# A change to a kernel

A Trainium2 kernel in Tile for eight cores. Each change is traced through the code before it is run; then its result is given, and at the end why.

## The inputs

From the reference program:

~~~python
D_MODEL = 1024
BATCH = 1
SEQ = 1024
DEPTH = 1
CHUNK = 64
Q_BLOCK = 128
A_HEADS = 8
A_HEAD_DIM = 64
A_WIDTH = A_HEADS * A_HEAD_DIM
IDX_HEADS = 4
IDX_DIM = 64
TOPK_MAX = 256
REL_BUCKETS = 32
REL_MAX_DIST = 128
SSM_GROUPS = 16
SSM_GROUP_CH = 16
SSM_WIDTH = SSM_GROUPS * SSM_GROUP_CH
SSM_STATE = 64
DT_MIN = 0.001
DT_MAX = 0.1
MEM_TOKENS = 256
MEM_HEADS = 4
MEM_HEAD_DIM = 64
MEM_WIDTH = MEM_HEADS * MEM_HEAD_DIM
N_BRANCHES = 3
FFN_DIM = 2816
NORM_EPS = 1e-6
IN_SPLITS = (A_WIDTH, A_HEAD_DIM, A_HEAD_DIM, IDX_HEADS * IDX_DIM, IDX_DIM, IDX_HEADS,
             SSM_WIDTH, MEM_WIDTH, N_BRANCHES * D_MODEL)
W_IN_COLS = (A_WIDTH + 2 * A_HEAD_DIM + IDX_HEADS * IDX_DIM + IDX_DIM + IDX_HEADS
             + SSM_WIDTH + MEM_WIDTH + N_BRANCHES * D_MODEL)
kernel_name = 'hybrid_dsa_s5_memory_macaron_block'
~~~

The reference program's inputs, by name, type and shape, before any split over the cores:

~~~text
x: bfloat16 [1, 1024, 1024]
mem: bfloat16 [1, 256, 1024]
ffn1_norm: bfloat16 [1, 1024]
ffn1_w_in: bfloat16 [1, 1024, 5632]
ffn1_w_out: bfloat16 [1, 2816, 1024]
mix_norm: bfloat16 [1, 1024]
w_in: bfloat16 [1, 1024, 4548]
a_q_gain: bfloat16 [1, 64]
a_k_gain: bfloat16 [1, 64]
rel_bias: bfloat16 [32, 8]
w_o_a: bfloat16 [1, 512, 1024]
ssm_lambda_re: bfloat16 [1, 16, 64]
ssm_lambda_im: bfloat16 [1, 16, 64]
ssm_log_dt: bfloat16 [1, 16]
ssm_b_re: bfloat16 [1, 16, 64, 16]
ssm_b_im: bfloat16 [1, 16, 64, 16]
ssm_c_re: bfloat16 [1, 16, 16, 64]
ssm_c_im: bfloat16 [1, 16, 16, 64]
ssm_d: bfloat16 [1, 256]
w_glu: bfloat16 [1, 256, 2048]
mem_norm: bfloat16 [1, 1024]
w_mem_kv: bfloat16 [1, 1024, 512]
m_q_gain: bfloat16 [1, 64]
m_k_gain: bfloat16 [1, 64]
w_o_m: bfloat16 [1, 256, 1024]
w_out: bfloat16 [1, 1024, 1024]
ffn2_norm: bfloat16 [1, 1024]
ffn2_w_in: bfloat16 [1, 1024, 5632]
ffn2_w_out: bfloat16 [1, 2816, 1024]
final_norm: bfloat16 [1, 1024]
~~~

## The kernel

This version passes the check below. Parts that the changes do not touch are left out, as marked.

~~~python
import contextlib
import numpy as np
import ml_dtypes
import concourse.bass as bass
from concourse import mybir
from concourse.libnrt import get_dma_mask_from_physical, logical_to_physical_core_id, PhysicalAddress
F32 = mybir.dt.float32
BF = mybir.dt.bfloat16
F16 = mybir.dt.float16
FR = mybir.dt.float32r
I32 = mybir.dt.int32
A = mybir.AluOpType
# ... lines 13 to 20 left out
NB = 12
# ... lines 22 to 82 left out
def kernel(tc, ins, outs, dbg=None):
    nc = tc.nc
    V, S, P, T, D = nc.vector, nc.scalar, nc.gpsimd, nc.tensor, nc.sync
# ... lines 86 to 88 left out
        if dbg is not None and name in dbg:
# ... lines 90 to 97 left out
    with es:
# ... lines 99 to 103 left out
        def big(name, dt=F32, n=1024):
            return pa.tile([128, n], dt, name=name, tag="A")
        def bank(name, dt=F32, n=512):
            return pb.tile([128, n], dt, name=name, tag="B")
        def bankc(name, dt=F32, n=512):
            return pc_.tile([128, n], dt, name=name, tag="C")
# ... lines 110 to 120 left out
        P.affine_select(out=idf[:], in_=idf[:], pattern=[[-1, 128]], compare_op=A.is_equal, fill=0.0,
                        base=0, channel_multiplier=1)
        jf = cp.tile([128, 128], F32, name="jf")
        P.memset(jf[:], 1.0)
        P.affine_select(out=jf[:], in_=jf[:], pattern=[[1, 128]], compare_op=A.is_equal, fill=0.0,
                        base=-127, channel_multiplier=1)
        idh = cp.tile([128, 128], F16, name="idh")
        V.tensor_copy(idh[:], idf[:])
        jh = cp.tile([128, 128], F16, name="jh")
# ... lines 130 to 142 left out
        def rbcast(pool, r, k, name, bk=bankc):
            dg = pool.tile([128, k, 128], F32, name=name + "_dg")
            for i in range(k):
                V.tensor_scalar(out=dg[:, i, :], in0=idf[:], scalar1=r[:, i:i + 1], scalar2=None, op0=A.mult)
            ps = bk(name + "_bp")
            T.matmul(ps[:, 0:k * 128], lhsT=ones[:], rhs=dg[:].rearrange("p a b -> p (a b)"), start=True, stop=True)
            rb = pool.tile([128, k * 128], F32, name=name + "_rb")
            S.copy(rb[:], ps[:, 0:k * 128])
            return rb
        def norm_T(pool, xt, gc, out, name, hook1, hook2, hook3, bank=bank, bk2=bankc):
            ss = pool.tile([128, 2], F32, name=name + "_ss")
            sq = pool.tile([128, 1024], BF, name=name + "_sq", tag="sq1", bufs=2)
            S.activation(out=sq[:], in_=xt[:, 0, :], func=AF.Square, accum_out=ss[:, 0:1])
            sq = pool.tile([128, 1024], BF, name=name + "_sq", tag="sq1", bufs=2)
            V.scalar_tensor_tensor(out=sq[:], in0=xt[:, 1, :], scalar=1.0, in1=xt[:, 1, :], op0=A.mult,
                                   op1=A.mult, accum_out=ss[:, 1:2])
            r = rstd_of(ss[:], 1024, 2, name)
            tps = []
            for q in range(2):
                tp = bank(name + "_tp", BF, 1024)
                for k in range(4):
                    for a in range(2):
                        o = (k * 2 + a) * 128
                        T.transpose(tp[:, o:o + 128], xt[:, a, (q * 4 + k) * 128:(q * 4 + k) * 128 + 128], idb[:])
                tps.append(tp)
            hook1()
            rb = rbcast(pool, r, 2, name, bk2)
            hook2()
            for k in range(8):
                V.scalar_tensor_tensor(out=out[:, k, :], in0=tps[k // 4][:, (k % 4) * 256:(k % 4) * 256 + 256],
                                       scalar=gc[:, k:k + 1], in1=rb[:], op0=A.mult, op1=A.mult)
                if k == 0:
                    hook3()
        def norm_rows(pool, x, grow, out, name):
            ss = pool.tile([128, 2], F32, name=name + "_ss")
            sq = pool.tile([128, 1024], BF, name=name + "_sq", tag="p", bufs=2)
            xg = pool.tile([128, 1024], F32, name=name + "_xg", tag="W", bufs=3)
            tps = []
            for q in range(2):
                sl = slice(q * 512, q * 512 + 512)
                S.activation(out=sq[:, sl], in_=x[:, sl], func=AF.Square, accum_out=ss[:, q:q + 1])
                V.tensor_tensor(out=xg[:, sl], in0=x[:, sl], in1=grow[:, sl], op=A.mult)
                tp = bank(name + "_tp")
                for k in range(4):
                    T.transpose(tp[:, k * 128:k * 128 + 128], xg[:, (q * 4 + k) * 128:(q * 4 + k) * 128 + 128], idf[:])
                tps.append(tp)
            v = pool.tile([128, 2], F32, name=name + "_v")
            V.tensor_scalar(out=v[:, 0:1], in0=ss[:, 0:1], scalar1=1.0 / 1024, scalar2=EPS, op0=A.mult, op1=A.add)
            V.scalar_tensor_tensor(out=v[:, 1:2], in0=ss[:, 1:2], scalar=1.0 / 1024, in1=v[:, 0:1], op0=A.mult, op1=A.add)
            r = pool.tile([128, 1], F32, name=name + "_r")
            P.tensor_tensor(out=r[:], in0=v[:, 1:2], in1=mhalf[:, 0:1], op=A.pow)
            rb = rbcast(pool, r, 1, name)
            for q in range(2):
                V.tensor_tensor(out=out(q), in0=tps[q][:].rearrange("p (k c) -> p k c", k=4),
                                in1=rb[:].unsqueeze(1).to_broadcast([128, 4, 128]), op=A.mult)
        snaps = []
        x1 = cp.tile([128, 1024], F32, name="x1")
        def ffn_load(jp, w_in, w_out, tag):
            w = 2 if jp < 5 else 1
            cw = 128 * w
            gch = chunk([128, 8, cw], tag + "g")
            D.dma_start(out=gch[:], in_=w_in[:, bass.ds(par * HID + jp * 256, cw)].rearrange("(k p) c -> p k c", p=128))
            uch = chunk([128, 8, cw], tag + "u")
            D.dma_start(out=uch[:], in_=w_in[:, bass.ds(par * HID + 2816 + jp * 256, cw)].rearrange("(k p) c -> p k c", p=128))
            och = chunk([128, w, 1024], tag + "o")
            D.dma_start(out=och[:], in_=w_out[jp * 256:jp * 256 + cw, :].rearrange("(a p) c -> p a c", p=128))
            return gch, uch, och
        def ffn2(halves, fpool, acc_own, acc_oth, chs):
            pss = {}
            def ups(j, hf):
                jp, a = j // 2, j % 2
                if hf == 0:
                    pss[j] = bank("f2ps")
                for (o, ch) in ((0, chs[jp][0]), (256, chs[jp][1])):
                    for k in range(8):
                        T.matmul(pss[j][:, o + hf * 128:o + hf * 128 + 128], lhsT=ch[:, k, a * 128:a * 128 + 128],
                                 rhs=halves[hf][:, k, :], start=(k == 0), stop=(k == 7))
            def downs(j):
                jp, a = j // 2, j % 2
                sl = fpool.tile([128, 256], F32, name="f2sl", tag="sl", bufs=3)
# ... lines 223 to 231 stand in the diff
            yield
            for jp in range(3, 6):
                chs.append(ffn_load(jp, w2, wo2, "f2"))
            for j in range(2):
                ups(j, 1)
                downs(j)
            for j in range(2, NJ):
                ups(j, 0)
                ups(j, 1)
                downs(j)
        def ffn1(h_t, fpool, acc_own, acc_oth, chs, chains, hook):
            wr = {}
            def conv(jp, q, i, e):
                ch = chs[jp][q]
                cf = ch[:].rearrange("p a b -> p (a b)")
                h = (1024 if jp < 5 else 512)
                r = wr[jp, q, i] = fpool.tile([128, h], FR, name="f1wr", tag="wr", bufs=11)
                (e.copy if e is S else e.tensor_copy)(r[:], cf[:, i * h:i * h + h])
            def slot():
                for c in list(chains):
                    if next(c, 0) is not None:
                        chains.remove(c)
            hids = {}
            def outs_mm(j):
                jp, a = j // 2, j % 2
                w = 2 if jp < 5 else 1
                per = 512 * w
                for (o, acc) in ((128, acc_oth), (0, acc_own)):
                    for n in range(2):
                        f = a * 1024 + n * 512
                        T.matmul(acc[:, n * 512:n * 512 + 512], lhsT=hids[j][:, o:o + 128],
                                 rhs=wr[jp, 2, f // per][:, f % per:f % per + 512], start=(j == 0), stop=(j == NJ - 1))
            for (q, i, e) in ((0, 0, S), (0, 1, S), (1, 0, S), (1, 1, V), (2, 0, P), (2, 1, V)):
                conv(0, q, i, e)
            hook()
            for j in range(NJ):
                jp, a = j // 2, j % 2
                cw = 256 if jp < 5 else 128
                ps = bank("f1ps")
                for (o, q) in ((0, 0), (256, 1)):
                    for k in range(8):
                        wt = wr[jp, q, k // 4][:, (k % 4) * cw:(k % 4) * cw + cw]
                        T.matmul(ps[:, o:o + 256], lhsT=wt[:, a * 128:a * 128 + 128], rhs=h_t[k], start=(k == 0), stop=(k == 7))
                slot()
                if jp < 5:
                    for (q, i, e) in (((0, 0, V), (0, 1, S), (1, 0, V)) if a == 0 else ((1, 1, V),)):
                        conv(jp + 1, q, i, e)
                sl = fpool.tile([128, 256], F32, name="f1sl", tag="sl", bufs=3)
                S.activation(out=sl[:], in_=ps[:, 0:256], func=AF.Silu)
                slot()
                hid = hids[j] = fpool.tile([128, 256], FR, name="f1hid", tag="hid", bufs=4)
                V.tensor_tensor(out=hid[:], in0=sl[:], in1=ps[:, 256:512], op=A.mult)
                if j > 0:
                    outs_mm(j - 1)
                if jp < 5 and a == 1:
                    conv(jp + 1, 2, 0, S)
                    conv(jp + 1, 2, 1, V)
                slot()
            while chains:
                slot()
            outs_mm(NJ - 1)
        pre = es.enter_context(tc.sbuf_pool(name="pre", bufs=1))
        with tc.sbuf_pool(name="f1", bufs=1) as fp:
            xb = fp.tile([128, 2, 1024], BF, name="xb")
            D.dma_start(out=xb[:, 0, :], in_=ins["x"][0, bass.ds(par * 128, 128), :])
            D.dma_start(out=xb[:, 1, :], in_=ins["x"][0, bass.ds((1 - par) * 128, 128), :])
            graw = fp.tile([32, 128], BF, name="graw")
            for i, n in enumerate(("ffn1_norm", "mix_norm", "mem_norm", "ffn2_norm")):
                D.dma_start(out=graw[i * 8:i * 8 + 8, :], in_=ins[n][0].rearrange("(k p) -> k p", p=128))
            K, part_a, part_b, part_c, part_d = _prep_first(tc, ins, pre, fp, bankc, pid, idf)
            gcol = pre.tile([128, 32], F32, name="gcol")
            def hook1():
                gps = bankc("gps", BF, 32)
                T.transpose(gps[:], graw[:], idb[0:32, 0:32])
                V.tensor_copy(gcol[:], gps[:])
                part_a()
            hT = fp.tile([128, 8, 256], FR, name="hT1")
            norm_T(fp, xb, gcol[:, 0:8], hT, "n1", hook1, part_b, part_c)
            acc_own = big("acc_own")
            acc_oth = big("acc_oth")
            chs = [ffn_load(0, w1, wo1, "f1")]
            K["gcol"], K["mhalf"] = gcol, mhalf
            K["more"] = lambda jp: chs.append(ffn_load(jp, w1, wo1, "f1"))
            a0, a1 = _prep(tc, ins, pre, fp, bankc, pid, idf, idh, rstd_of, fscr, K)
            chs += [ffn_load(jp, w1, wo1, "f1") for jp in range(3, 6)]
            pr = fp.tile([128, 1024], F32, name="pr1")
            if True:
                ffn1([hT[:, k, :] for k in range(8)], fp, acc_own, acc_oth, chs, [a1, a0], part_d)
                po = fp.tile([128, 1024], F32, name="po1", tag="wr", bufs=11)
                V.tensor_copy(po[:, 0:512], acc_oth[:, 0:512])
                S.copy(po[:, 512:1024], acc_oth[:, 512:1024])
                _mem_kv(tc, ins, K, pre, fp, bank, chunk)
            K["mhalf"] = mhalf
            ms.close()
            K["gmix"] = gain_row("mix_norm", pre)
            g2r = gain_row("ffn2_norm", pre)
            _pair_exchange(tc, pr[:], po[:], "xa")
            x1a = fp.tile([128, 1024], F32, name="x1a", tag="wr", bufs=11)
            V.scalar_tensor_tensor(out=x1a[:], in0=acc_own[:], scalar=0.5, in1=xb[:, 0, :], op0=A.mult, op1=A.add)
            for n in range(2):
                sl = slice(n * 512, n * 512 + 512)
                V.scalar_tensor_tensor(out=x1[:, sl], in0=pr[:, sl], scalar=0.5, in1=x1a[:, sl], op0=A.mult, op1=A.add)
        dump("x1", x1[:])
        x2 = cp.tile([128, 1024], F32, name="x2")
        with tc.sbuf_pool(name="mid", bufs=1, reuse_waits="tile") as mp:
            E_ = mybir.EngineType
            with tc.manual_schedule(engines={E_.PE, E_.Activation, E_.DVE, E_.Pool}):
              _middle(tc, ins, dump, cp, mp, wp, big, bank, bankc, norm_rows, rbcast, gcol, chunk, gain_row, rstd_of, x1, x2, pid,
                    idf, jf, idh, jh, idb, win, fscr, K)
        dump("x2", x2[:])
        with tc.sbuf_pool(name="f2", bufs=1, reuse_waits="tile") as fp:
            gf = gain_row("final_norm", fp)
            h2a, h2b = fp.tile([128, 8, 128], F16, name="h2T"), fp.tile([128, 8, 128], F16, name="h2r")
# ... lines 345 to 359 stand in the diff
            x3, x3g = fp.tile([128, 1024], F32, name="x3"), fp.tile([128, 1024], F32, name="x3g")
            ss3, v3 = fp.tile([128, 2], F32, name="ss3"), fp.tile([128, 2], F32, name="v3")
            sq3 = fp.tile([128, 1024], BF, name="sq3")
            hs = [slice(0, 512), slice(512, 1024)]
            for n in range(2):
                V.scalar_tensor_tensor(out=x3[:, hs[n]], in0=pr[:, hs[n]], scalar=0.5, in1=x3a[:, hs[n]], op0=A.mult, op1=A.add)
                S.activation(out=sq3[:, hs[n]], in_=x3[:, hs[n]], func=AF.Square, accum_out=ss3[:, n:n + 1])
            V.tensor_scalar(out=v3[:, 0:1], in0=ss3[:, 0:1], scalar1=1.0 / 1024, scalar2=EPS, op0=A.mult, op1=A.add)
            V.scalar_tensor_tensor(out=v3[:, 1:2], in0=ss3[:, 1:2], scalar=1.0 / 1024, in1=v3[:, 0:1], op0=A.mult, op1=A.add)
            for n in range(2):
                V.tensor_tensor(out=x3g[:, hs[n]], in0=x3[:, hs[n]], in1=gf[:, hs[n]], op=A.mult)
            r3 = fp.tile([128, 1], F32, name="r3")
            P.tensor_tensor(out=r3[:], in0=v3[:, 1:2], in1=mhalf[:, 0:1], op=A.pow)
            ob = fp.tile([128, 1024], BF, name="ob")
            V.tensor_scalar(out=ob[:, hs[0]], in0=x3g[:, hs[0]], scalar1=r3[:, 0:1], scalar2=None, op0=A.mult)
            S.activation(out=ob[:, hs[1]], in_=x3g[:, hs[1]], func=AF.Copy, scale=r3[:, 0:1])
            every = fp.tile([128, 8, 1024], BF, name="every")
            _gather_root(tc, every, ob[:], "og")
            with tc.If(pid == 0):
                for r in (0,) + ORDER:
                    D.dma_start(out=outs[0][0, r * 128:r * 128 + 128, :], in_=(every[:, r, :] if r else ob[:]))
class _Prio:
    def __init__(self, tc, eng, at):
        self.tc, self.eng, self.at = tc, eng, at
    def __getattr__(self, name):
        f = getattr(self.eng, name)
        def call(*a, **k):
            with self.tc.high_priority(self.tc.tile_snap_priority() - self.at):
                return f(*a, **k)
        return call
def _prep_first(tc, ins, pre, tmp, bank, pid, idf):
    nc = tc.nc
    V, S, P, T, D = nc.vector, nc.scalar, nc.gpsimd, nc.tensor, nc.sync
    t = lambda shape, dt, name, **kw: pre.tile(shape, dt, name=name, **kw)
    u = lambda shape, dt, name, **kw: tmp.tile(shape, dt, name=name, **kw)
    sm = lambda name: t([128, 8], F32, name)
    k64 = lambda name: t([128, 8, 8], F32, name)
    prm, praw, pld = t([8, 3, 128], F32, "prm"), t([8, 3, 128], BF, "praw"), t([8, 2], BF, "pld")
    D.dma_start(out=praw[:, 0, :], in_=ins["ssm_lambda_re"][0].flatten().rearrange("(i q) -> i q", i=8))
    D.dma_start(out=praw[:, 1, :], in_=ins["ssm_lambda_im"][0].flatten().rearrange("(i q) -> i q", i=8))
    D.dma_start(out=pld[:], in_=ins["ssm_log_dt"][0].rearrange("(i q) -> i q", i=8))
    ctab = nc.inline_tensor(_core_tables(), name="core_tables")
    tab = t([128, 17], F32, "tab")
    D.dma_start(out=tab[:], in_=ctab[bass.ds(pid, 1), :, :].rearrange("a p f -> (a p) f"))
    pc = t([128, 3, 8], F32, "pc")
    lr, li = pc[:, 0, :], pc[:, 1, :]
    dt_, adt, th, mag = sm("dt"), sm("adt"), sm("th"), sm("mag")
    n1 = t([128, 128], F32, "n1")
    RP = [u([128, 512], F32, f"RP{i}") for i in range(2)]
    ca, cf, cs_, sn_, ci, cw = k64("ca"), k64("cf"), k64("ccs"), k64("csn"), t([128, 8, 8], I32, "ci"), k64("cw")
    nj = tab[:, 1:9].unsqueeze(1).to_broadcast([128, 8, 8])
    mj = tab[:, 9:17].unsqueeze(1).to_broadcast([128, 8, 8])
    e8 = lambda ap: ap.unsqueeze(2).to_broadcast([128, 8, 8])
    pps = []
    def part_a():
        V.tensor_copy(praw[:, 2, :].rearrange("p (a b) -> p a b", a=2), pld[:].unsqueeze(2).to_broadcast([8, 2, 64]))
        V.tensor_copy(prm[:], praw[:])
        pp = bank("pp")
        for i in range(3):
            T.transpose(pp[:, i * 8:i * 8 + 8], prm[:, i, :], idf[0:8, 0:8])
        pps.append(pp)
        P.iota(n1[:], pattern=[[1, 128]], base=1, channel_multiplier=0, allow_small_or_imprecise_dtypes=True)
    def part_b():
        V.tensor_copy(pc[:].rearrange("p a b -> p (a b)"), pps[0][:, 0:24])
        S.activation(out=dt_[:], in_=pc[:, 2, :], func=AF.Exp)
    def part_c():
        V.tensor_tensor(out=adt[:], in0=lr, in1=dt_[:], op=A.mult)
        V.scalar_tensor_tensor(out=th[:], in0=li, scalar=1.0 / TWO_PI, in1=dt_[:], op0=A.mult, op1=A.mult)
        y2s = []
        for i in range(2):
            y2 = u([128, 512], F32, "y2", tag="tA", bufs=3)
            P.tensor_tensor(out=y2[:].rearrange("p (k c) -> p k c", k=4), in0=adt[:, 4 * i:4 * i + 4].unsqueeze(2).to_broadcast([128, 4, 128]),
                            in1=n1[:].unsqueeze(1).to_broadcast([128, 4, 128]), op=A.mult)
            y2s.append(y2)
        K["y2s"] = y2s
        V.tensor_tensor(out=ca[:], in0=e8(adt[:]), in1=nj, op=A.mult)
    def part_d():
        S.activation(out=mag[:], in_=adt[:], func=AF.Exp)
        S.activation(out=cw[:], in_=ca[:], func=AF.Exp)
        for i in range(2):
            S.activation(out=RP[i][:], in_=K["y2s"][i][:], func=AF.Exp)
        V.tensor_tensor(out=cw[:], in0=cw[:], in1=mj, op=A.mult)
    K = dict(pc=pc, tab=tab, adt=adt, th=th, n1=n1, RP=RP, mag=mag, cw=cw, ca=ca, cf=cf, cs_=cs_, sn_=sn_, ci=ci, nj=nj, mj=mj)
    return K, part_a, part_b, part_c, part_d
def _prep(tc, ins, pre, tmp, bank, pid, idf, idh, rstd_of, fscr, K):
    nc = tc.nc
    V, S, P, T, D = nc.vector, nc.scalar, nc.gpsimd, nc.tensor, nc.sync
# ... lines 447 to 486 left out
    WR, WI = k64("WR"), k64("WI")
    COS, SIN = t([128, 1024], F32, "COS"), t([128, 1024], F32, "SIN")
    RCr, RSr = t([128, 1024], BF, "RCr"), t([128, 1024], BF, "RSr")
    BT = [t([128, 8, 128], FR, nm) for nm in ("BTr", "BTi")]
    Cr, Ci = t([128, 8, 32], F32, "cc_re"), t([128, 8, 32], F32, "cc_im")
    CrR, CiN, CiNf = t([128, 8, 32], BF, "CrR"), t([128, 8, 32], BF, "CiN"), t([128, 8, 32], F32, "CiNf")
    cmask, one, i8, pw = t([128, 1024], BF, "cmask"), t([128, 1], BF, "one"), t([128, 8], F32, "i8"), t([128, NB + 1], F32, "pw")
    hmT = u([128, 8, 256], F16, "hmT")
    K.update(f0=f0, fr=fr, fi=fi, WR=WR, WI=WI, COS=COS, SIN=SIN, RCr=RCr, RSr=RSr, BT=BT, Cr=Cr, Ci=Ci, CrR=CrR, CiN=CiN,
             CiNf=CiNf, cmask=cmask, one=one, i8=i8, pw=pw, hmT=hmT)
# ... lines 497 to 502 left out
        V.tensor_tensor(out=out, in0=in_, in1=tmpf, op=A.subtract)
    def scalars():
# ... lines 505 to 509 left out
        P.tensor_tensor(out=den[:], in0=lr, in1=lr, op=A.mult)
        P.tensor_tensor(out=d2[:], in0=li, in1=li, op=A.mult)
        P.tensor_tensor(out=den[:], in0=den[:], in1=d2[:], op=A.add)
        yield
        S.activation(out=sn[:], in_=f0[:], func=AF.Sin, scale=6.283185)
        S.activation(out=cs[:], in_=f1[:], func=AF.Sin, scale=6.283185)
        V.reciprocal(out=den[:], in_=den[:])
        V.tensor_tensor(out=ca[:], in0=e8(f0[:]), in1=nj, op=A.mult)
        frac(ca[:], ca[:], ci[:], cf[:], 0)
        yield
        S.activation(out=sn_[:], in_=ca[:], func=AF.Sin, scale=6.283185)
        P.tensor_tensor(out=ar[:], in0=mag[:], in1=cs[:], op=A.mult)
        P.tensor_tensor(out=ai[:], in0=mag[:], in1=sn[:], op=A.mult)
        P.tensor_scalar(out=am[:], in0=ar[:], scalar1=-1.0, scalar2=None, op0=A.add)
        P.tensor_tensor(out=fr[:], in0=am[:], in1=lr, op=A.mult)
        P.tensor_tensor(out=d2[:], in0=ai[:], in1=li, op=A.mult)
        P.tensor_tensor(out=fr[:], in0=fr[:], in1=d2[:], op=A.add)
        P.tensor_tensor(out=fr[:], in0=fr[:], in1=den[:], op=A.mult)
        P.tensor_tensor(out=fi[:], in0=ai[:], in1=lr, op=A.mult)
        P.tensor_tensor(out=d2[:], in0=am[:], in1=li, op=A.mult)
        P.tensor_tensor(out=fi[:], in0=fi[:], in1=d2[:], op=A.subtract)
        P.tensor_tensor(out=fi[:], in0=fi[:], in1=den[:], op=A.mult)
# ... lines 532 to 534 left out
        S.activation(out=cs_[:], in_=ca[:], func=AF.Sin, scale=6.283185)
        yield
        V.tensor_tensor(out=WR[:], in0=cw[:], in1=cs_[:], op=A.mult)
        V.tensor_tensor(out=WI[:], in0=cw[:], in1=sn_[:], op=A.mult)
# ... lines 539 to 564 left out
        P.iota(i8[:], pattern=[[1, 8]], base=0, channel_multiplier=0, allow_small_or_imprecise_dtypes=True)
# ... lines 566 to 571 left out
    def matrices():
        fs = u([8, FW], BF, "fs", tag="ohf")
        yield
        for c in range(0, FW, 512):
# ... lines 576 to 579 left out
            S.copy(fs[:, c:c + n], bp[0:8, 0:n])
# ... lines 581 to 589 left out
        V.tensor_tensor(out=bbr[:], in0=bc_raw[:, 0], in1=h16(fr[:]), op=A.mult)
        V.tensor_tensor(out=bt[:], in0=bc_raw[:, 1], in1=h16(fi[:]), op=A.mult)
        V.tensor_tensor(out=bbr[:], in0=bbr[:], in1=bt[:], op=A.subtract)
        yield
        V.tensor_tensor(out=bbi[:], in0=bc_raw[:, 1], in1=h16(fr[:]), op=A.mult)
        V.tensor_tensor(out=bt[:], in0=bc_raw[:, 0], in1=h16(fi[:]), op=A.mult)
        V.tensor_tensor(out=bbi[:], in0=bbi[:], in1=bt[:], op=A.add)
        pads, pss = {}, {}
        for st in range(6):
# ... lines 599 to 604 left out
            if st >= 2:
                S.copy(BT[(st - 2) // 2][:, (st % 2) * 4:(st % 2) * 4 + 4, :], pss[st - 2][:].rearrange("p (k c) -> p k c", k=4))
# ... lines 607 to 622 left out
        V.tensor_scalar(out=CiNf[:], in0=Ci[:], scalar1=-1.0, scalar2=None, op0=A.mult)
        V.tensor_copy(CiN[:], CiNf[:])
    def memory():
# ... lines 626 to 630 left out
        V.tensor_scalar(out=v[:], in0=mss[:], scalar1=1.0 / 1024, scalar2=EPS, op0=A.mult, op1=A.add)
        yield
        mr = u([128, 2], F32, "mr")
        P.tensor_tensor(out=mr[:], in0=v[:], in1=K["mhalf"][:, 0:2], op=A.pow)
        yield
        mn = []
        for a in range(2):
            mn.append(u([128, 1024], F16, "memn", tag="sq1", bufs=2))
            S.activation(out=mn[a][:], in_=mx[:, a, :], func=AF.Copy, scale=mr[:, a:a + 1])
            yield
        for q in range(4):
            tp = bank("mtp", F16, 512)
# ... lines 643 to 657 left out
def _mem_kv(tc, ins, K, pre, tmp, bank, chunk):
    nc = tc.nc
    V, S = nc.vector, nc.scalar
    hmT = K["hmT"]
    kvc, mks = pre.tile([128, 2, 512], F16, name="kvc"), pre.tile([128, 8], F32, name="mks")
# ... lines 663 to 667 left out
    for a in range(2):
# ... lines 669 to 671 left out
        S.copy(kvc[:, a, :], kvp[:])
        q = tmp.tile([128, 512], F32, name="tA", tag="tA", bufs=3)
        S.activation(out=q[:, 0:256], in_=kvp[:, 0:256], func=AF.Square)
        V.tensor_reduce(out=mks[:, a * 4:a * 4 + 4], in_=q[:, 0:256].rearrange("p (k c) -> p k c", k=4), axis=AX, op=A.add)
    K.update(kvc=kvc, mks=mks)
def _middle(tc, ins, dump, cp, mp, wp, big, bank, bankc, norm_rows, rbcast, gcol, chunk, gain_row, rstd_of, x1, x2, pid,
            idf, jf, idh, jh, idb, win, fscr, K):
    nc = tc.nc
    V, S, P, T, D = nc.vector, nc.scalar, nc.gpsimd, nc.tensor, nc.sync
# ... lines 681 to 699 left out
    COS, SIN, RCr, RSr, BT, Cr, Ci, CrR, CiN, dbc, WR, WI, i8, cmask, one = (K[n] for n in (
        "COS", "SIN", "RCr", "RSr", "BT", "Cr", "Ci", "CrR", "CiN", "dbc", "WR", "WI", "i8", "cmask", "one"))
# ... lines 702 to 704 left out
    junk = t([128, 1], F32, "junk")
    mscr = nc.dram_tensor("mark_scr", [1, 128], F32, kind="Internal")
    gmix, mhalf = K["gmix"], K["mhalf"]
    S.activation(out=junk[:], in_=i8[:, 0:1], func=AF.Exp)
    qhi, qlo = t([128, 512], F16, "qhi"), t([128, 512], F16, "qlo")
    qT, qmT = t([128, 8, 128], F16, "qT"), t([128, 2, 128], F16, "qmT")
# ... lines 711 to 736 left out
    mkT = t([128, 2, 256], F16, "mkT")
# ... lines 738 to 740 left out
    def mem_kv_T():
        for a in range(2):
            tk = bank("tkm", F16, 256)
# ... lines 744 to 752 left out
    hhi, hlo = t([128, 8, 128], F16, "hhi", tag="hhi"), t([128, 8, 128], F16, "hlo", tag="hlo")
    for q in range(2):
        S.copy(hhi[:, q * 4:q * 4 + 4, :], v3(h32[:, q * 512:q * 512 + 512], 4))
    for q in range(2):
        V.tensor_tensor(out=hlo[:, q * 4:q * 4 + 4, :], in0=v3(h32[:, q * 512:q * 512 + 512], 4), in1=hhi[:, q * 4:q * 4 + 4, :], op=A.subtract)
# ... lines 758 to 760 left out
    kk = t([128, 128], F16, "kk")
    V.tensor_copy(kk[0:64, :], pki[0:64, 0:128])
    V.tensor_tensor(out=kk[64:128, :], in0=pki[0:64, 0:128], in1=kk[0:64, :], op=A.subtract)
    KI = t([128, 8, 128], F16, "KI", tag="KI")
    _all_gather(tc, KI[:], kk[:], "gk")
    p1 = big("p1")
# ... lines 767 to 773 left out
    S.copy(qid[:], p1[:, 128:384].rearrange("p (h d) -> p h d", h=4).unsqueeze(2).to_broadcast([128, 4, 2, 64]))
    wif, kaf, kv = t([128, 4], F32, "wif"), t([128, 64], F32, "kaf"), t([128, 192], F16, "kv")
# ... lines 776 to 779 left out
    twi = bankc("twi")
    T.matmul(twi[:, 0:4], lhsT=jf[:], rhs=wif[:], start=True, stop=True)
    S.copy(qhi[:], tqi[:])
    V.tensor_tensor(out=qlo[0:64, :], in0=tqi[0:64, :], in1=qhi[0:64, :], op=A.subtract)
    wab, wsg = t([128, 4], F32, "wab"), t([128, 4], F32, "wsg")
    S.activation(out=wab[:], in_=twi[:, 0:4], func=AF.Abs, scale=1.0 / 16)
    S.activation(out=wsg[:], in_=twi[:, 0:4], func=AF.Sign)
# ... lines 787 to 792 left out
    S.activation(out=sq13[:, 512:576], in_=kaf[:], func=AF.Square)
    S.activation(out=sq13[:, 0:512], in_=p2[:], func=AF.Square)
    sps = {}
    def score_mm(h):
        sp = sps[h] = big("sp")
# ... lines 798 to 804 left out
        S.activation(out=rel[:], in_=sps[h][:], func=AF.Relu, scale=wab[:, h:h + 1])
# ... lines 806 to 813 left out
    def ssm_in(hf, q):
        if True:
            bps = bankc("bups")
# ... lines 817 to 820 left out
            S.copy(o[:], bps[:])
# ... lines 822 to 834 left out
        P.tensor_tensor(out=a[:], in0=a[:], in1=b[:], op=(A.add if q == 0 else A.subtract))
# ... lines 836 to 857 left out
        P.tensor_tensor(out=E[:, 0], in0=c_e, in1=ze[:, 0], op=A.mult)
        P.tensor_tensor(out=e1[:], in0=s_e, in1=ze[:, 1], op=A.mult)
        P.tensor_tensor(out=E[:, 0], in0=E[:, 0], in1=e1[:], op=A.subtract)
        P.tensor_tensor(out=E[:, 1], in0=s_e, in1=ze[:, 0], op=A.mult)
        P.tensor_tensor(out=e1[:], in0=c_e, in1=ze[:, 1], op=A.mult)
        P.tensor_tensor(out=E[:, 1], in0=E[:, 1], in1=e1[:], op=A.add)
        _all_gather(tc, EA[:], E[:].rearrange("p a b -> p (a b)"), "ge")
    s0 = t([128, 2, 8], F32, "s0")
    cc_ = k64("c1"), k64("c2"), k64("c3"), k64("c4")
    def ssm_carry_prod():
        er = EA[:, :, 0:8].rearrange("p j i -> p i j")
        ei = EA[:, :, 8:16].rearrange("p j i -> p i j")
        c1, c2, c3, c4 = cc_
        P.tensor_tensor(out=c1[:], in0=WR[:], in1=er, op=A.mult)
        P.tensor_tensor(out=c2[:], in0=WI[:], in1=ei, op=A.mult)
        P.tensor_tensor(out=c1[:], in0=c1[:], in1=c2[:], op=A.subtract)
        P.tensor_tensor(out=c3[:], in0=WR[:], in1=ei, op=A.mult)
        P.tensor_tensor(out=c4[:], in0=WI[:], in1=er, op=A.mult)
        P.tensor_tensor(out=c3[:], in0=c3[:], in1=c4[:], op=A.add)
    def ssm_carry_sum():
        for q in range(2):
            c = cc_[2 * q]
            P.tensor_tensor(out=c[:, :, 0:4], in0=c[:, :, 0:4], in1=c[:, :, 4:8], op=A.add)
            P.tensor_tensor(out=c[:, :, 0:2], in0=c[:, :, 0:2], in1=c[:, :, 2:4], op=A.add)
            P.tensor_tensor(out=s0[:, q].unsqueeze(2), in0=c[:, :, 0:1], in1=c[:, :, 1:2], op=A.add)
    G1, G2 = t([128, 8, 32], BF, "G1"), t([128, 8, 32], BF, "G2")
    def ssm_carry_mats():
        h32_ = lambda ap: ap.unsqueeze(2).to_broadcast([128, 8, 32])
        g1, g2 = t([128, 8, 32], F32, "g1", tag="g1"), t([128, 8, 32], F32, "g2", tag="g2")
        P.tensor_tensor(out=g1[:], in0=Cr[:], in1=h32_(s0[:, 0]), op=A.mult)
        P.tensor_tensor(out=g2[:], in0=Ci[:], in1=h32_(s0[:, 1]), op=A.mult)
        P.tensor_tensor(out=G1[:], in0=g1[:], in1=g2[:], op=A.subtract)
        g1, g2 = t([128, 8, 32], F32, "g1", tag="g1"), t([128, 8, 32], F32, "g2", tag="g2")
        P.tensor_tensor(out=g1[:], in0=K["CiNf"][:], in1=h32_(s0[:, 0]), op=A.mult)
        P.tensor_tensor(out=g2[:], in0=Cr[:], in1=h32_(s0[:, 1]), op=A.mult)
        P.tensor_tensor(out=G2[:], in0=g1[:], in1=g2[:], op=A.subtract)
    yd, y = t([128, 256], F32, "yd"), t([128, 256], F32, "y")
    y3, ys, ysT = t([128, 256], F32, "y3"), t([128, 256], F16, "ys"), t([128, 256], F16, "ysT")
    yps = []
    def ssm_y_mm():
        yp = bankc("yp")
        for i in range(8):
            o = yp[:, i * 32:i * 32 + 32]
            for q, (l, r) in enumerate(((xr, CrR), (xi, CiN), (RCr, G1), (RSr, G2))):
                T.matmul(o, lhsT=l[:, i * 128:i * 128 + 128], rhs=r[:, i, :], start=(q == 0), stop=(q == 3))
        yps.append(yp)
    def ssm_y():
        V.tensor_tensor(out=y[:], in0=yd[:], in1=yps[0][:, 0:256], op=A.add)
    def ssm_gelu_a():
        P.tensor_tensor(out=y3[:], in0=y[:], in1=y[:], op=A.mult)
        P.tensor_scalar(out=y3[:], in0=y3[:], scalar1=0.044715, scalar2=1.0, op0=A.mult, op1=A.add)
        P.tensor_tensor(out=y3[:], in0=y3[:], in1=y[:], op=A.mult)
    def ssm_gelu_b():
        S.activation(out=y3[:], in_=y3[:], func=AF.Tanh, scale=0.7978845608028654)
        P.tensor_scalar(out=y3[:], in0=y3[:], scalar1=0.5, scalar2=0.5, op0=A.mult, op1=A.add)
        P.tensor_tensor(out=ys[:], in0=y3[:], in1=y[:], op=A.mult)
    tyss = []
    def ssm_ysT():
        tys = bankc("tys", F16, 256)
        for i in range(2):
            T.transpose(tys[:, i * 128:i * 128 + 128], ys[:, i * 128:i * 128 + 128], idh[:])
        tyss.append(tys)
    def ssm_ysT_act():
        S.copy(ysT[:], tyss[0][:])
    sb, ga = t([128, 1024], F16, "sb"), t([128, 1024], F16, "ga")
    glups = {}
    def glu_mm(g, part):
        ps = glups[g, part] = bankc("glu")
        ww = wg[part]
        for d in range(4):
            for k in range(2):
                T.matmul(ps[:, d * 128:d * 128 + 128], lhsT=ww[:, k, (g * 4 + d) * 128:(g * 4 + d) * 128 + 128],
                         rhs=ysT[:, k * 128:k * 128 + 128], start=(k == 0), stop=(k == 1))
    def glu_act(g, part):
        sl = slice(g * 512, g * 512 + 512)
        if part == 1:
            S.activation(out=sb[:, sl], in_=glups[g, part][:], func=AF.Tanh, scale=0.5)
        else:
# ... lines 936 to 945 stand in the diff
        elif i == 1:
            V.scalar_tensor_tensor(out=mb[:], in0=sb[:], scalar=1.0, in1=mb[:], op0=A.add, op1=A.mult)
        else:
            V.scalar_tensor_tensor(out=mb[:], in0=mb[:], scalar=0.5, in1=omf[:], op0=A.mult, op1=A.add)
    gts = t([128, 3072], F16, "gts")
    gps = {}
    def gate_mm(n):
        ps = gps[n] = bankc("pg")
        for d in range(4):
            for k in range(8):
                T.matmul(ps[:, d * 128:d * 128 + 128], lhsT=wG[n](k, d * 128, d * 128 + 128), rhs=hhi[:, k, :],
                         start=(k == 0), stop=(k == 7))
    def gate_act(n):
        S.activation(out=gts[:, n * 512:n * 512 + 512], in_=gps[n][:], func=AF.Tanh, scale=0.5)
    pm, pmT = t([128, 1024], F16, "pm", tag="pm"), t([128, 1024], F16, "pmT", tag="pmT")
    ms, mnm = t([128, 4], F32, "ms"), t([128, 4], F32, "mnm")
    lms = {}
    def mem_logits(q):
        lm = lms[q] = bankc("lm")
        for hf in range(2):
            T.matmul(lm[:, hf * 256:hf * 256 + 256], lhsT=qmT[q * 64:q * 64 + 64, hf, :], rhs=mkT[q * 64:q * 64 + 64, hf, :], start=True, stop=True)
    def mem_max(q):
        V.tensor_reduce(out=mnm[:, q * 2:q * 2 + 2], in_=v3(lms[q][:], 2), axis=AX, op=A.max, negate=True)
    def mem_exp(q):
        for hf in range(2):
            h = hf * 2 + q
            S.activation(out=pm[:, h * 256:h * 256 + 256], in_=lms[q][:, hf * 256:hf * 256 + 256], func=AF.Exp,
                         bias=mnm[:, q * 2 + hf:q * 2 + hf + 1], accum_out=ms[:, h:h + 1])
    tpms = []
    def mem_pT_mm():
        tpm = bankc("tpmm", F16, 1024)
        for k in range(8):
            T.transpose(tpm[:, k * 128:k * 128 + 128], pm[:, k * 128:k * 128 + 128], idh[:])
        tpms.append(tpm)
    def mem_pT_act():
        S.copy(pmT[:], tpms[0][:])
    omn, omT, omf = t([128, 256], F16, "omn"), t([128, 256], F16, "omT"), t([128, 1024], F16, "omf")
    mri = t([128, 4], F32, "mri")
    oms = []
    def mem_pv():
        om_acc = bankc("om_acc")
        for h in range(4):
            for a in range(2):
                T.matmul(om_acc[:, h * 64:h * 64 + 64], lhsT=pmT[:, (h * 2 + a) * 128:(h * 2 + a) * 128 + 128], rhs=kvc[:, a, 256 + h * 64:256 + h * 64 + 64], start=(a == 0), stop=(a == 1))
        oms.append(om_acc)
    def mem_o():
        V.reciprocal(out=mri[:], in_=ms[:])
        V.tensor_tensor(out=v3(omn[:], 4), in0=v3(oms[0][:, 0:256], 4), in1=mri[:].unsqueeze(2).to_broadcast([128, 4, 64]), op=A.mult)
    toms, omps = [], {}
    def mem_oT_mm():
        tom = bankc("tom", F16, 256)
        for i in range(2):
            T.transpose(tom[:, i * 128:i * 128 + 128], omn[:, i * 128:i * 128 + 128], idh[:])
        toms.append(tom)
    def mem_oT_act():
        S.copy(omT[:], toms[0][:])
    def mem_proj_mm(n):
        ps = omps[n] = bankc("omp")
        for d in range(4):
            for k in range(2):
                T.matmul(ps[:, d * 128:d * 128 + 128], lhsT=wom[:, k, (n * 4 + d) * 128:(n * 4 + d) * 128 + 128],
                         rhs=omT[:, k * 128:k * 128 + 128], start=(k == 0), stop=(k == 1))
    def mem_proj_act(n):
        S.copy(omf[:, n * 512:n * 512 + 512], omps[n][:])
    score_mm(0)
    score_mm(1)
    p3 = bankc("p3")
    for k in range(8):
        T.matmul(p3[:], lhsT=hhi[:, k, :], rhs=wU(k), start=(k == 0), stop=(k == 7))
    s13, r9, r4 = t([128, 13], F32, "s13"), t([128, 9], F32, "r9"), t([128, 4], F32, "r4")
    v13 = t([128, 13], F32, "v13")
    V.tensor_reduce(out=s13[:, 0:9], in_=v3(sq13[:, 0:576], 9), axis=AX, op=A.add)
    V.tensor_scalar(out=v13[:, 0:9], in0=s13[:, 0:9], scalar1=1.0 / 64, scalar2=EPS, op0=A.mult, op1=A.add)
    P.tensor_tensor(out=r9[:], in0=v13[:, 0:9], in1=mhalf[:, 0:9], op=A.pow)
    score_acc(0)
    score_mm(2)
    score_acc(1)
    un = t([128, 256], F32, "un")
    S.copy(un[:], p3[:, 0:256])
    qmf = t([128, 4, 64], F32, "qmf")
    S.activation(out=sq13[:, 576:832], in_=p3[:, 256:512], func=AF.Square)
    S.copy(qmf[:], v3(p3[:, 256:512], 4))
    tu = bankc("tu", F32, 256)
# ... lines 1029 to 1031 left out
    kn = t([128, 2, 64], F16, "kn")
    qn, qmn = t([128, 512], F16, "qn"), t([128, 256], F16, "qmn")
    V.tensor_scalar(out=kn[:], in0=kaf[:].unsqueeze(1).to_broadcast([128, 2, 64]), scalar1=r9[:, 8:9], scalar2=None, op0=A.mult)
    tkk = bankc("tkk", F16, 128)
    T.transpose(tkk[:], kn[:].rearrange("p a d -> p (a d)"), idh[:])
    V.tensor_tensor(out=v3(qn[:]), in0=v3(p2[:]), in1=r9[:, 0:8].unsqueeze(2).to_broadcast([128, 8, 64]), op=A.mult)
# ... lines 1038 to 1040 left out
    S.copy(uT[:], tu[:])
    ssm_in(0, 0)
    S.activation(out=kv[:, 0:128], in_=tkk[:], func=AF.Copy, scale=gk[:])
    KV = t([128, 8, 192], F16, "KV")
# ... lines 1045 to 1052 left out
    def q_T():
        tq = bank("tq", F16, 512)
# ... lines 1055 to 1063 left out
        V.tensor_reduce(out=s13[:, 9:13], in_=v3(sq13[:, 576:832], 4), axis=AX, op=A.add)
        V.tensor_scalar(out=v13[:, 9:13], in0=s13[:, 9:13], scalar1=1.0 / 64, scalar2=EPS, op0=A.mult, op1=A.add)
    def qm_norm():
        P.tensor_tensor(out=r4[:], in0=v13[:, 9:13], in1=mhalf[:, 0:4], op=A.pow)
        P.tensor_tensor(out=v3(qmn[:], 4), in0=qmf[:], in1=r4[:].unsqueeze(2).to_broadcast([128, 4, 64]), op=A.mult)
        P.tensor_tensor(out=kk3, in0=kk3, in1=mkr[:].rearrange("p (a h) -> p a h", a=2).unsqueeze(3).to_broadcast([128, 2, 4, 64]), op=A.mult)
        P.tensor_tensor(out=yd[:], in0=un[:], in1=dbc[:], op=A.mult)
    def qm_T():
        tqm = bank("tqm", F16, 256)
# ... lines 1073 to 1076 left out
        S.activation(out=qmT[:], in_=v3(tqs[1][:], 2), func=AF.Copy, scale=gmq[:])
# ... lines 1078 to 1080 left out
    def logits(h):
        lg = lgs[h] = big("lg")
# ... lines 1083 to 1112 left out
    for i in range(NB):
        ns = 320 if i in scans else 528
        cA, cD = t([128, 1], F32, "cA", tag="cA", bufs=2), t([128, 1], F32, "cD", tag="cD", bufs=2)
        S.activation(out=cmpa[:, 0:1024 - ns], in_=score[:, ns:1024], func=AF.Sign, scale=-1.0, bias=mid[:], accum_out=cA[:])
        V.tensor_scalar(out=cmpo[:, 0:ns], in0=score[:, 0:ns], scalar1=mid[:], scalar2=None, op0=A.is_ge, op1=A.add, accum_out=cD[:])
        ml = t([128, 1], F32, "ml", tag="ml", bufs=2)
        V.tensor_tensor(out=ml[:], in0=mid[:], in1=stp[:, i + 1:i + 2], op=A.subtract)
        c = t([128, 1], F32, "cc", tag="cc", bufs=2)
        V.tensor_scalar(out=c[:], in0=cD[:], scalar1=2.0, scalar2=(1024.0 - ns) - 512.0, op0=A.mult, op1=A.add)
        if i in scans:
            ssm_scan(*scans[i])
        g = t([128, 1], F32, "gg", tag="gg", bufs=2)
        V.tensor_scalar(out=g[:], in0=cA[:], scalar1=c[:], scalar2=stp[:, i:i + 1], op0=A.is_le, op1=A.mult)
        m2 = t([128, 1], F32, "m2", tag="m2", bufs=2)
        V.tensor_tensor(out=m2[:], in0=g[:], in1=ml[:], op=A.add)
        mid = m2
        for f in bg.get(i, ()):
            f()
    hi = t([128, 1], F32, "hi")
    V.scalar_tensor_tensor(out=hi[:], in0=stp[:, NB:NB + 1], scalar=1.0625, in1=mid[:], op0=A.mult, op1=A.add)
    cg = t([128, 1], F32, "cg")
    gt = t([128, 1024], BF, "gt", tag="KI")
    V.tensor_scalar(out=gt[:], in0=score[:], scalar1=hi[:], scalar2=None, op0=A.is_gt, op1=A.add, accum_out=cg[:])
    low = t([128, 1024], F32, "low", tag="W", bufs=3)
    V.scalar_tensor_tensor(out=low[:], in0=gt[:], scalar=-2e30, in1=score[:], op0=A.mult, op1=A.add)
    m8 = t([128, 8], F32, "m8")
    V.max(out=m8[:], in_=low[:])
    ix = t([128, 1], F32, "ix")
    V.tensor_scalar(out=ix[:], in0=cg[:], scalar1=-1.0, scalar2=255.0, op0=A.mult, op1=A.add)
    V.tensor_scalar(out=ix[:], in0=ix[:], scalar1=7.0, scalar2=0.0, op0=A.min, op1=A.max)
    m8x = t([128, 8], F32, "m8x")
    tau = t([128, 1], F32, "tau")
    V.scalar_tensor_tensor(out=m8x[:], in0=i8[:], scalar=ix[:], in1=m8[:], op0=A.is_equal, op1=A.mult, accum_out=tau[:])
    V.tensor_scalar(out=tau[:], in0=tau[:], scalar1=-5e29, scalar2=None, op0=A.max)
    tA_ = t([128, 1024], BF, "tsg", tag="tsg")
    S.activation(out=tA_[:], in_=score[:], func=AF.Sign, scale=-1.0, bias=tau[:])
    eq = t([128, 1024], BF, "eq", tag="hlo")
    V.tensor_scalar(out=eq[:], in0=score[:], scalar1=tau[:], scalar2=None, op0=A.is_equal)
    n2, m8g = t([128, 1], F32, "n2"), t([128, 8], F32, "m8g")
    V.tensor_scalar(out=m8g[:], in0=m8[:], scalar1=tau[:], scalar2=None, op0=A.is_gt, op1=A.add, accum_out=n2[:])
    cum = t([128, 1024], F32, "cum", tag="W", bufs=3)
    V.tensor_tensor_scan(out=cum[:], data0=one[:].to_broadcast([128, 1024]), data1=eq[:], initial=0.0, op0=A.mult, op1=A.add)
    V.tensor_tensor(out=n2[:], in0=n2[:], in1=cg[:], op=A.add)
    V.tensor_scalar(out=n2[:], in0=n2[:], scalar1=-1.0, scalar2=256.0, op0=A.mult, op1=A.add)
    mem_pT_mm()
    gate_act(3)
    mem_pT_act()
    gate_mm(4)
    gate_mm(5)
    V.scalar_tensor_tensor(out=gt[:], in0=cum[:], scalar=n2[:], in1=tA_[:], op0=A.is_gt, op1=A.add)
    M = t([128, 1024], BF, "M", tag="hlo")
    V.tensor_scalar(out=M[:], in0=gt[:], scalar1=1.0, scalar2=-30000.0, op0=A.is_ge, op1=A.mult)
    dump("sel", M[:])
    ps_, pTs, tps = {}, {}, {}
    lms_, nns = {}, {}
    def soft_max(h):
        lm_ = lms_[h] = W8("lmk", tag="W", bufs=3)
        nm = t([128, 1], F32, "nm", tag="nm", bufs=3)
        V.tensor_tensor_reduce(out=lm_[:], in0=lgs[h][:], in1=M[:], op0=A.add, op1=A.max, scale=1.0, scalar=-3e38, accum_out=nm[:])
        nn = nns[h] = t([128, 1], F32, "nn", tag="nn", bufs=3)
        V.tensor_scalar(out=nn[:], in0=nm[:], scalar1=-1.0, scalar2=None, op0=A.mult)
    def soft_exp(h):
        p = ps_[h] = t([128, 1024], F16, "p", tag="p", bufs=2)
        S.activation(out=p[:], in_=lms_[h][:], func=AF.Exp, bias=nns[h][:], accum_out=rs[:, h:h + 1])
    def trans(h):
        tp = tps[h] = bank("tpp", F16, 1024)
        for k in range(8):
            T.transpose(tp[:, k * 128:k * 128 + 128], ps_[h][:, k * 128:k * 128 + 128], idh[:])
    def evac(h):
        pT = pTs[h] = t([128, 1024], F16, "pT", tag="pT", bufs=2)
        (V.tensor_copy if h in (1, 3, 4, 5, 7) else S.copy)(pT[:], tps[h][:])
    def pv(h):
        for k in range(8):
            T.matmul(oacc[:, h * 64:h * 64 + 64], lhsT=pTs[h][:, k * 128:k * 128 + 128], rhs=KV[:, k, 128:192], start=(k == 0), stop=(k == 7))
    for h in range(4, 8):
        load_bias(h)
    ab = {
# ... lines 1190 to 1201 stand in the diff
    soft_max(1)
    soft_exp(0)
    for h in range(8):
        if h + 1 < 8:
            soft_exp(h + 1)
        if h < 2:
            gate_act(4 + h)
        if h + 2 < 8:
            soft_max(h + 2)
        trans(h)
        if h > 0:
            pv(h - 1)
        if h + 3 < 8:
            logits(h + 3)
        evac(h)
# ... lines 1217 to 1224 stand in the diff
    V.tensor_tensor(out=v3(on[:]), in0=v3(oacc[:]), in1=ri[:].unsqueeze(2).to_broadcast([128, 8, 64]), op=A.mult)
    to = bank("to", F16, 512)
    for i in range(4):
# ... lines 1228 to 1235 stand in the diff
    for g in range(2):
        oap = (bank if g else bankc)("oap")
        for d in range(4):
            for k in range(4):
                T.matmul(oap[:, d * 128:d * 128 + 128], lhsT=woa[k // 2][:, k % 2, (g * 4 + d) * 128:(g * 4 + d) * 128 + 128],
                         rhs=oT[:, k * 128:k * 128 + 128], start=(k == 0), stop=(k == 3))
        oaps.append(oap)
    for g in range(2):
        sl = slice(g * 512, g * 512 + 512)
        V.scalar_tensor_tensor(out=ma[:, sl], in0=gts[:, sl], scalar=1.0, in1=oaps[g][:], op0=A.add, op1=A.mult)
        V.tensor_tensor(out=mT[:, sl], in0=ma[:, sl], in1=mb[:, sl], op=A.add)
        for n in range(2):
            for k in range(g * 4, g * 4 + 4):
                T.matmul(xo[:, n * 512:n * 512 + 512], lhsT=mT[:, k * 128:k * 128 + 128],
                         rhs=wo[k // 2][:, k % 2, n * 512:n * 512 + 512], start=(k == 0), stop=(k == 7))
    for n in range(2):
        sl = slice(n * 512, n * 512 + 512)
        V.scalar_tensor_tensor(out=x2[:, sl], in0=xo[:, sl], scalar=0.5, in1=x1[:, sl], op0=A.mult, op1=A.add)
~~~

## The check

Each version is built for the chip and then run in the instruction-level simulator with its race detector on. The run must end, and the outputs must be finite and agree with the reference within bounds. A version can fail by a data race, a semaphore race, a deadlock, NaN or inf, wrong values, a read of memory that it has not written, or a refusal by the build. The simulator fills memory that was never written with NaN and refuses most reads of bytes that still belong to an earlier tile. Tile gives a tile its slot at its first write; tiles of one tag take their slots in the order in which the code first writes them, while other ready work may be reordered; a deadlock over slots is found when the kernel is built. The race detector takes semaphore waits and drains, with what follows from them, as order. Queue order serves between TensorE's matmuls and transposes, except in the row-tile case below; on another engine it does not order a compute instruction's write after an earlier compute instruction's read, whatever the distance. It also counts as data races, when nothing orders them, two engines on one PSUM bank and 32-partition quadrant, reads included; two matmuls from different row tiles of one tiling mode into one bank and quadrant; and two Pool instructions in which different Q7 cores both read or both write the same 16 partitions, the cores being counted from each operand's start partition. A wait on an engine's compute instruction covers its earlier compute instructions. Most reads of SBUF or PSUM bytes last written under another tensor's name are refused, padding included.

## Change 1, to the kernel above

~~~diff
--- before.py
+++ after.py
@@ -223,9 +223,9 @@
                 S.activation(out=sl[:], in_=pss[j][:, 0:256], func=AF.Silu)
                 hid = fpool.tile([128, 256], F16, name="f2hid", tag="hid", bufs=4)
                 V.tensor_tensor(out=hid[:], in0=sl[:], in1=pss[j][:, 256:512], op=A.mult)
-                for (o, acc) in ((128, acc_oth), (0, acc_own)):
+                for (o, acc) in ((128, None), (0, acc_own)):
                     for n in range(2):
-                        T.matmul(acc[:, n * 512:n * 512 + 512], lhsT=hid[:, o:o + 128],
+                        T.matmul(acc_oth[n][:] if o else acc[:, n * 512:n * 512 + 512], lhsT=hid[:, o:o + 128],
                                  rhs=chs[jp][2][:, a, n * 512:n * 512 + 512], start=(j == 0), stop=(j == NJ - 1))
             ups(0, 0)
             ups(1, 0)
@@ -345,15 +345,15 @@
             chs = [ffn_load(jp, w2, wo2, "f2") for jp in range(3)]
             norm_rows(fp, x2, g2r, lambda q: h2a[:, q * 4:q * 4 + 4, :], "n2")
             acc_own = big("acc_own2")
-            acc_oth = big("acc_oth2")
+            acc_oth = [bankc(f"acc_oth2{n}") for n in range(2)]
             ff2 = ffn2((h2a, h2b), fp, acc_own, acc_oth, chs)
             next(ff2)
             _pair_exchange(tc, h2b[:].rearrange("p k c -> p (k c)"), h2a[:].rearrange("p k c -> p (k c)"), "xb")
             next(ff2, None)
-            po = fp.tile([128, 1024], F32, name="po2")
-            pr = fp.tile([128, 1024], F32, name="pr2")
-            V.tensor_copy(po[:, 0:512], acc_oth[:, 0:512])
-            S.copy(po[:, 512:1024], acc_oth[:, 512:1024])
+            po = fp.tile([128, 1024], F16, name="po2")
+            pr = fp.tile([128, 1024], F16, name="pr2")
+            V.tensor_copy(po[:, 0:512], acc_oth[0][:])
+            S.copy(po[:, 512:1024], acc_oth[1][:])
             _pair_exchange(tc, pr[:], po[:], "xc")
             x3a = fp.tile([128, 1024], F32, name="x3a")
             V.scalar_tensor_tensor(out=x3a[:], in0=acc_own[:], scalar=0.5, in1=x2[:], op0=A.mult, op1=A.add)
@@ -936,10 +936,7 @@
             S.copy(ga[:, sl], glups[g, part][:])
     mb = t([128, 1024], F16, "mb")
     def merge_p(i):
-        if i == 0:
-            P.tensor_scalar(out=gts[:, 2048:3072], in0=gts[:, 2048:3072], scalar1=1.0, scalar2=None, op0=A.add)
-        else:
-            P.tensor_tensor(out=omf[:], in0=gts[:, 2048:3072], in1=omf[:], op=A.mult)
+        P.scalar_tensor_tensor(out=omf[:], in0=gts[:, 2048:3072], scalar=1.0, in1=omf[:], op0=A.add, op1=A.mult)
     def merge_b(i):
         if i == 0:
             V.scalar_tensor_tensor(out=mb[:], in0=gts[:, 1024:2048], scalar=1.0, in1=ga[:], op0=A.add, op1=A.mult)
@@ -1190,12 +1187,11 @@
         0: (mem_pv,),
         1: (mem_o, ssm_y_mm),
         2: (ssm_y, ssm_gelu_a, mem_oT_mm),
-        3: (mem_oT_act,),
-        4: (ssm_gelu_b, lambda: mem_proj_mm(0), lambda: merge_p(0)),
-        5: (lambda: mem_proj_act(0), ssm_ysT, lambda: mem_proj_mm(1)),
-        6: (ssm_ysT_act, lambda: glu_mm(0, 0), lambda: mem_proj_act(1), lambda: merge_p(2)),
-        7: (lambda: glu_act(0, 0), lambda: glu_mm(1, 0), lambda: glu_mm(0, 1), lambda: glu_act(1, 0), lambda: glu_act(0, 1),
-            lambda: glu_mm(1, 1)),
+        3: (mem_oT_act, ssm_gelu_b, lambda: mem_proj_mm(0)),
+        4: (lambda: mem_proj_act(0), ssm_ysT, lambda: mem_proj_mm(1)),
+        5: (ssm_ysT_act, lambda: mem_proj_act(1), lambda: merge_p(2), lambda: glu_mm(0, 0), lambda: glu_mm(1, 0)),
+        6: (lambda: glu_act(0, 0), lambda: glu_act(1, 0), lambda: glu_mm(0, 1)),
+        7: (lambda: glu_act(0, 1), lambda: merge_b(0)),
     }
     soft_max(0)
     logits(2)
@@ -1217,8 +1213,8 @@
         for f in ab.get(h, ()):
             f()
     pv(7)
+    glu_mm(1, 1)
     glu_act(1, 1)
-    S.activation(out=junk[:], in_=i8[:, 0:1], func=AF.Silu)
     ri = t([128, 8], F32, "ri")
     V.reciprocal(out=ri[:], in_=rs[:])
     on = t([128, 512], F16, "on")
@@ -1228,8 +1224,9 @@
         T.transpose(to[:, i * 128:i * 128 + 128], on[:, i * 128:i * 128 + 128], jh[:])
     oT = t([128, 512], F16, "oT")
     S.copy(oT[:], to[:])
-    for i in range(3):
-        merge_b(i)
+    S.activation(out=junk[:], in_=i8[:, 0:1], func=AF.Silu)
+    merge_b(1)
+    merge_b(2)
     ma, mT = t([128, 1024], F16, "ma", tag="pmT"), t([128, 1024], F16, "mT", tag="p", bufs=2)
     xo = big("xo")
     oaps = []
~~~

### Trace

1. The hunks, in order.
 - `ffn2`/`downs`: the `acc_oth` destination becomes `acc_oth[n][:]`, one tile per 512-column half.
 - f2 block: `acc_oth` becomes two `bankc` tiles (tag "C", one bank each) in place of one `big` tile (tag "A"). `po2` and `pr2` go from F32 to F16, and the two evacuations read the separate tiles.
 - `merge_p`: two Pool instructions become one `P.scalar_tensor_tensor` on `omf`, reading `gts[:, 2048:3072]`.
 - `ab`: the schedule of memory, SSM and GLU work is moved earlier; `merge_b(0)` enters trip 7 and `glu_mm(1, 1)` leaves it.
 - After the loop: `glu_mm(1, 1)` is placed before `glu_act(1, 1)`, and the Silu junk activation moves after `S.copy(oT[:], to[:])`.
 - `merge_b(1)` and `merge_b(2)` replace the three-trip loop.

2. Destination expression in `downs`. The pairs are `(128, None)` and `(0, acc_own)`. For o=128 the conditional takes `acc_oth[n][:]`, so `None[...]` is never evaluated. For o=0 it takes `acc[:, n * 512:n * 512 + 512]`, unchanged. Each half is 512 fp32, or 2048 bytes, exactly one bank. The Trainium skill's PSUM page says that a `first_mm` matmul clears bits over its whole bank on the quadrants it writes. Do two accumulation groups share a bank? `acc_oth[0]`, `acc_oth[1]` and the two halves of `acc_own` are four banks with one group each, open from j=0 to j=NJ-1, so no group clears another's bits.

3. Tag "C" in f2. Both accumulators are live from `downs(0)` to the evacuations, so they need two slots. Is there a second slot? The pool lines are left out. In f1, `acc_own` and `acc_oth` are both live in tag "A", which takes four banks. `ups(0, 0)` and `ups(1, 0)` hold two "B" banks. That leaves at most two banks for "C", and code such as `glu_mm(1,0); glu_mm(0,1)` before `glu_act(1,0)` is written for two. The exact count is not printed, but two fits all of this. Does another "C" tile fall inside the accumulators' lifetime? `norm_rows(..., "n2")` uses `bankc` in `rbcast`, and `S.copy(rb[:], ps[...])` ends that tile first. The first write of `acc_oth[0]` needs `hid`, which needs `h2a` or `h2b`, hence that norm. From there to the end the printed f2 lines call no `bankc`. No slot cycle appears with two slots.

4. Evacuation. `V.tensor_copy(po[:, 0:512], acc_oth[0][:])` and `S.copy(po[:, 512:1024], acc_oth[1][:])` read two different banks, so VectorE and ScalarE do not meet in one bank and quadrant. Each follows the last matmul into its tile by a dependency that Tile tracks. Both write F16 into SBUF, where the PSUM narrow-write warning does not apply.

5. The F16 exchange. `_pair_exchange` is left out. Does it accept a 1024-element F16 operand? The "xb" call already passes `h2b` and `h2a`, each [128, 8, 128] F16 flattened to [128, 1024]. The "xc" call now has the same element count and dtype. Both cores build the same layout, so the receive address moves alike on both. Is `pr` written before its read? It is filled by the exchange, then read as `in0=pr[:, hs[n]]` beside F32 `x3a`, under the same name. Could the peer's data land while middle tiles still use those bytes? The peer sends `po` only after its second half of ffn2, which needs this core's `h2a`, made from `x2`; the final `x2` write stands at the end of the middle. Space falls by 4 KiB per partition. Rounding a half-FFN partial sum to F16 is a relative error near 5e-4, scaled by 0.5 and finally stored in BF16, so it does not exceed the output's own rounding.

6. `merge_p`. Before: gts := gts+1, then omf := gts*omf. Now: omf := (gts+1)*omf, the same value with one rounding fewer. Does anything read `gts[:, 2048:3072]` expecting the 1.0 already added? `merge_b(0)` reads 1024:2048 and the `ma` lines read `gts[:, sl]` within 0:1024, so no printed reader does. Operands are SBUF F16, all starting at partition 0, so each Q7 core stays on its own partitions. Is the instruction accepted on Pool? The surviving printed Pool calls include `tensor_tensor` and `tensor_scalar`, but no `scalar_tensor_tensor`. PSUM is not involved. The Trainium skill does not say whether this form is refused on GPSIMD, so a build refusal cannot be shown and remains as residual risk.

7. Producers of `omf` and `gts`. `gate_act(4)` and `gate_act(5)` run in trips 0 and 1 and write columns 2048:3072. `mem_proj_act(0)` is in trip 4 and `mem_proj_act(1)` in trip 5, directly before `merge_p(2)`. `omf` is therefore fully written before the in-place operation, and `merge_b(2)` reads it after the loop.

8. "C" slots through the head loop, taking two slots in order of first write. `gate_mm(4)` and `gate_mm(5)` hold both.
 - h=0: `gate_act(4)` frees one, and `mem_pv` takes it.
 - h=1: `gate_act(5)` frees the other; `mem_o` reads `om_acc`; `ssm_y_mm` takes the gate-5 slot.
 - h=2: `ssm_y` reads `yp`; `mem_oT_mm` takes the `om_acc` slot.
 - h=3: `mem_oT_act` reads `tom`; `mem_proj_mm(0)` takes the `yp` slot.
 - h=4: `mem_proj_act(0)` reads it; `ssm_ysT` takes the `tom` slot and `mem_proj_mm(1)` the omp-0 slot.
 - h=5: `ssm_ysT_act` and `mem_proj_act(1)` free both; `glu_mm(0,0)` and `glu_mm(1,0)` take them.
 - h=6: both `glu_act` calls free them; `glu_mm(0,1)` takes one.
 - h=7: `glu_act(0,1)` frees it.
 - After `pv(7)`: `glu_mm(1,1)` takes the glu(1,0) slot and `glu_act(1,1)` reads it. Then `oap` for g=0 takes a free slot.
 Every reader that frees a slot stands earlier in the code than the write that needs it, so program order on the manually scheduled engines makes no cycle.

9. Data order in the moved calls. `mem_proj_mm(0)` needs `omT`, written by `mem_oT_act` earlier in trip 3. `ssm_gelu_b` needs `y3` from `ssm_gelu_a` in trip 2. `ssm_ysT` in trip 4 needs `ys` from trip 3. The GLU matmuls in trip 5 need `ysT`, written at the start of that trip. Python dictionaries also hold: `glups[0,0]`, `[1,0]`, `[0,1]` and `[1,1]` are each set before their `glu_act`, and `omps`, `tyss` and `toms` likewise.

10. `merge_b` split. `merge_b(0)` in trip 7 needs both `ga` halves, written by `glu_act(0,0)` and `glu_act(1,0)` in trip 6, and the `gts` range 1024:2048, whose `gate_act(3)` is before the loop; `gate_act(2)` is not printed but the schedule of gates is untouched. `merge_b(1)` needs both `sb` halves, the last from `glu_act(1, 1)` before it. `merge_b(2)` follows. `mb` is complete before `mT` reads it.

11. The junk Silu now follows the `oT` copy. It writes only `junk`, which no printed line reads, from initialised `i8`. Copies fall between Tanh and Silu as before, so it changes no value.

12. Weighing. No certain fault was found. The riskiest new access is the pair of persistent "C" accumulators, closed by the f2 lines calling no further `bankc` after `acc_oth` and by the two-slot bank budget. The next risk is the Pool `scalar_tensor_tensor`, whose acceptance by the build is not settled on the page. The forecast is that the version passes, with a build refusal as the likeliest alternative.

Verdict before the run: it passes the check (chance of passing: 75 in 100).

### Result

The version was refused by the build.

~~~text
ValueError: I-2352: Engine Pool is invalid for TensorScalarPtr instruction. Must be DVE. A scalar_tensor_tensor runs only on the Vector engine (DVE), and the compiler refuses the program. Use nc.vector.scalar_tensor_tensor
~~~

## Why change 1 failed

Another version passed the same check. Against the failing version:

~~~diff
--- before.py
+++ after.py
@@ -936,7 +936,10 @@
             S.copy(ga[:, sl], glups[g, part][:])
     mb = t([128, 1024], F16, "mb")
     def merge_p(i):
-        P.scalar_tensor_tensor(out=omf[:], in0=gts[:, 2048:3072], scalar=1.0, in1=omf[:], op0=A.add, op1=A.mult)
+        if i == 0:
+            P.tensor_scalar(out=gts[:, 2048:3072], in0=gts[:, 2048:3072], scalar1=1.0, scalar2=None, op0=A.add)
+        else:
+            P.tensor_tensor(out=omf[:], in0=gts[:, 2048:3072], in1=omf[:], op=A.mult)
     def merge_b(i):
         if i == 0:
             V.scalar_tensor_tensor(out=mb[:], in0=gts[:, 1024:2048], scalar=1.0, in1=ga[:], op0=A.add, op1=A.mult)
@@ -1188,7 +1191,7 @@
         1: (mem_o, ssm_y_mm),
         2: (ssm_y, ssm_gelu_a, mem_oT_mm),
         3: (mem_oT_act, ssm_gelu_b, lambda: mem_proj_mm(0)),
-        4: (lambda: mem_proj_act(0), ssm_ysT, lambda: mem_proj_mm(1)),
+        4: (lambda: mem_proj_act(0), lambda: merge_p(0), ssm_ysT, lambda: mem_proj_mm(1)),
         5: (ssm_ysT_act, lambda: mem_proj_act(1), lambda: merge_p(2), lambda: glu_mm(0, 0), lambda: glu_mm(1, 0)),
         6: (lambda: glu_act(0, 0), lambda: glu_act(1, 0), lambda: glu_mm(0, 1)),
         7: (lambda: glu_act(0, 1), lambda: merge_b(0)),
~~~

The first change replaces the two arms of `merge_p` with one call: `P.scalar_tensor_tensor(out=omf[:], in0=gts[:, 2048:3072], scalar=1.0, in1=omf[:], op0=A.add, op1=A.mult)`. `P` is `nc.gpsimd`, the Pool engine. The build lowers this form to the instruction that the message calls `TensorScalarPtr` and refuses it: "Engine Pool is invalid for TensorScalarPtr instruction. Must be DVE." The deciding rule, that a `scalar_tensor_tensor` runs only on the Vector engine, comes from the message. The message names only the engine, not shapes, dtypes, slots or order, and the call `lambda: merge_p(2)` in the `ab` table is enough to put the instruction into the program.

The repair restores the two Pool instructions, `P.tensor_scalar` adding 1.0 to `gts[:, 2048:3072]` and `P.tensor_tensor` multiplying into `omf`. Because the addition again needs its own call, the repair also puts `lambda: merge_p(0)` into trip 4, ahead of `merge_p(2)` in trip 5; without it the factor would lack its 1.0. This is a cure: the refused instruction is gone and `merge_p` computes what it did before the change.

On a chip. The build refuses this version, so no program exists and nothing reaches a chip.

The trace in hindsight. Step 6 went wrong. It asked "Is the instruction accepted on Pool?", noted that the printed Pool calls include "no `scalar_tensor_tensor`", and then left the matter as "residual risk" while the forecast went to a pass. Every printed `scalar_tensor_tensor` of the passing kernel is a `V.` call, including `merge_b` directly below, while `merge_p` spelt the same add-and-multiply as two Pool instructions. That pattern was evidence of an engine limit, though not proof; the explicit rule stands only in the message. Step 12 named the "C" accumulators as the riskiest access and ranked this one second.

Step 11 has a small slip: "Copies fall between Tanh and Silu as before" is false, because before the change the junk Silu stood directly after the Tanh of `glu_act(1, 1)` and `S.copy(oT[:], to[:])` came after it. Its conclusion that no value changes does not depend on this. The message contradicts nothing in steps 2 to 5 and 8 to 10, and the accumulator and F16 exchange edits remain in the version that passed.

To carry over. When a change fuses two Pool instructions into one, check that the new instruction form exists on Pool: `scalar_tensor_tensor` is accepted only on the Vector engine. A form that the passing kernel issues only through `V` deserves to be ranked as a likely refusal.
